# A change to a kernel

A Trainium2 kernel in raw Bass. Each change is traced through the code before it is run; then its result is given, and at the end why.

## The inputs

From the reference program:

~~~python
D_MODEL = 1024
BATCH = 1
SEQ = 2048
DEPTH = 1
HEAD_DIM = 64
N_HEADS_A = 8
N_KV_A = 2
N_HEADS_B = 8
D_A = N_HEADS_A * HEAD_DIM
D_KV_A = N_KV_A * HEAD_DIM
D_B = N_HEADS_B * HEAD_DIM
D_MIX = D_A + D_B
D_IN = D_A + 2 * D_KV_A + 3 * D_B
D_FF = 4 * D_MODEL
D_PLE = 256
GRID_W = 64
ROPE_THETA = 10000.0
ROPE_HALF = HEAD_DIM // 2
Q_BLOCK = 128
DILATED_PATTERNS = ((128, 1), (512, 4), (2048, 16))
N_BUCKETS = 32
MAX_DISTANCE = 1024
EPS = 1e-6
NEG_BIG = -1e30
kernel_name = "hymba_axial_gqa_dilated_swa_encoder_layer"
_drawn_inputs = setup_inputs
def setup_inputs(seed: int = 0) -> dict:
    key = jax.random.key(seed)
    ks = jax.random.split(key, 20)
    nrm = lambda k, shape, scale: jax.random.normal(k, shape, jnp.float32) * scale
    gain = lambda k, shape: 1.0 + 0.05 * jax.random.normal(k, shape, jnp.float32)
    return {
        "x": nrm(ks[0], (BATCH, SEQ, D_MODEL), 1.0),
        "p": nrm(ks[1], (DEPTH, BATCH, SEQ, D_PLE), 1.0),
        "w_in": nrm(ks[2], (DEPTH, D_MODEL, D_IN), D_MODEL ** -0.5),
        "g_attn_pre": gain(ks[3], (DEPTH, D_MODEL)),
        "g_q": gain(ks[4], (DEPTH, HEAD_DIM)),
        "g_k": gain(ks[5], (DEPTH, HEAD_DIM)),
        "g_out_a": gain(ks[6], (DEPTH, D_A)),
        "g_out_b": gain(ks[7], (DEPTH, D_B)),
        "w_out": nrm(ks[8], (DEPTH, D_MIX, D_MODEL), D_MIX ** -0.5),
        "g_attn_post": gain(ks[9], (DEPTH, D_MODEL)),
        "rel_bias": nrm(ks[10], (N_BUCKETS, N_HEADS_B), 0.5),
        "g_mlp_pre": gain(ks[11], (DEPTH, D_MODEL)),
        "w_ff1": nrm(ks[12], (DEPTH, D_MODEL, D_FF), D_MODEL ** -0.5),
        "w_ff2": nrm(ks[13], (DEPTH, D_FF, D_MODEL), D_FF ** -0.5),
        "g_mlp_post": gain(ks[14], (DEPTH, D_MODEL)),
        "g_ple": gain(ks[15], (DEPTH, D_MODEL)),
        "w_ple_gate": nrm(ks[16], (DEPTH, D_MODEL, D_MODEL), D_MODEL ** -0.5),
        "w_ple_proj": nrm(ks[17], (DEPTH, D_PLE, D_MODEL), D_PLE ** -0.5),
    }
def setup_inputs(seed=0):
    import zlib
    import numpy as np
    out = dict(_drawn_inputs(seed))
    spreads = {}
    factors = {'g_ple': 23.875}
    for name, (base, spread) in spreads.items():
        noise = np.random.default_rng([zlib.crc32(name.encode()), seed]).standard_normal(out[name].shape)
        drawn = base * np.exp(spread * noise) if base else spread * noise
        out[name] = __import__('jax').numpy.asarray(drawn.astype(out[name].dtype))
    for name, factor in factors.items():
        out[name] = (out[name] * factor).astype(out[name].dtype)
    return out
~~~

## The kernel

This version passes the check below. Parts that the changes do not touch are left out, as marked.

~~~python
import math
from contextlib import ExitStack
import numpy as np
import concourse.bass as bass
from concourse import mybir
from concourse.alu_op_type import AluOpType as ALU
F32 = mybir.dt.float32
F32R = mybir.dt.float32r
ACT = mybir.ActivationFunctionType
AXX = mybir.AxisListType.X
P = 128
D = 1024
S = 2048
HD = 64
NHA, NKV, NHB = 8, 2, 8
D_AB = 512
D_FF = 4096
KD = D // P
# ... lines 19 to 21 left out
RES = 4
SUB = S // RES
PAD = 16
EPS = 1e-6
NEG = -1e30
BANK = 512
# ... lines 28 to 37 left out
class Kit:
    def __init__(self, nc, ctx, phase):
        self.nc, self.ctx, self.phase = nc, ctx, phase
    def sb(self, name, shape, dt=F32, side=None):
        return self.ctx.enter_context(self.nc.sbuf_tensor(f"{self.phase}_{name}", shape, dt, side=side))
    def banks(self, n=8):
        return [self.ctx.enter_context(self.nc.psum_tensor(f"{self.phase}_bank{i}", [P, BANK], F32)) for i in range(n)]
    def sem(self, name):
        return self.ctx.enter_context(self.nc.semaphore(f"{self.phase}_{name}"))
    def sems(self, name, n):
        return [self.sem(f"{name}{i}") for i in range(n)]
class HeadInputs:
    NU = S // P
    VT = NU + RES * RES
    QK_DMAS, V_DMAS = 4, 1 + 2 * RES * (RES - 1)
# ... lines 53 to 55 left out
        self.q_in = k.sb("q_in", [P, self.NU, 2 * HD])
        self.k_in = k.sb("k_in", [P, self.NU, 2 * HD])
        self.v_in = k.sb("v_in", [P, self.VT, HD])
        self.t_near = k.sb("t_near", [P, TABLE_W - OWN_W])
        self.t_own = [k.sb(f"t_own{u}", [P, 7 * P]) for u in range(2)]
        self.qk_dma, self.v_dma, self.t_dma = k.sem("qk_dma"), k.sem("v_dma"), k.sem("t_dma")
    def load_qk(self, sp, h):
        for to, name in ((self.q_in, "qB"), (self.k_in, "kB")):
# ... lines 64 to 68 left out
    def load_v(self, sp, h):
        v_in, vB = self.v_in, self.scr["vB"]
# ... lines 71 to 81 left out
    def load_near(self, sp, h):
        a = self.scr["table"][bass.ds(h, 1), :, :]
        sp.dma_start(self.t_near[:].rearrange("p (v n) -> p v n", v=7),
                     bass.AP(a.tensor, a.offset + OWN_W + 2 * P - 1,
                             [[ROWS_W - 1, P], [P + 2 * PAD + P, 7], [1, P + 2 * PAD]])).then_inc(self.t_dma, 16)
# ... lines 87 to 112 left out
def project_phase(nc, x, w_in, g_pre, g_q, g_k, rope, ident_d, rel_bias, onehot, scr, step, ident):
# ... lines 114 to 125 left out
    with ExitStack() as ctx:
# ... lines 127 to 176 left out
        def _(sp):
# ... lines 178 to 180 left out
            sp.dma_start(ident[:], ident_d).then_inc(first_in, 16)
# ... lines 182 to 191 left out
            for row in (0, PAD + S):
                sp.dma_start(scr["vB"][row:row + PAD, :], zrow[:]).then_inc(pad_out, 16)
# ... lines 194 to 234 left out
        def _(pool):
# ... lines 236 to 247 left out
            with pool.Fori(0, NBLK // 2) as it:
                for c in range(2 * NCH):
# ... lines 250 to 260 left out
                    pool.tensor_tensor(w_sp[1][:, half, :], w_raw[:, slot, :], w_sp[0][:, half, :].bitcast(F32),
                                       ALU.subtract).then_inc(w_lo, 1)
        @block.tensor
        def _(pe):
            def turn(nb, t):
                pe.wait_ge(xn_done, nb * TT + t + 1)
                for half in range(2):
                    if not (isinstance(nb, int) and t == 0):
                        pe.wait_ge(lo_done, (nb * TT + t) * 2 + half - 1)
                    for j in range(4):
                        kk = 4 * half + j
                        mm = pe.transpose(tp[half][:, j * P:(j + 1) * P], xn[:, t % 2, kk * P:(kk + 1) * P], ident[:])
                    mm.then_inc(tp_done, 1)
# ... lines 274 to 277 left out
            with pe.Fori(0, NBLK // 2) as it:
                for u in range(2):
                    b = it * 2 + u
                    for i in range(NCH):
# ... lines 282 to 286 left out
                        first, last = k0 == 0, k0 + n_k == KD
# ... lines 288 to 313 left out
        def _(act):
# ... lines 315 to 319 left out
            def hi_part(nb, t, par):
                for half in range(2):
                    act.wait_ge(tp_done, (nb * TT + t) * 2 + half + 1)
                    act.activation(xT[par][0][:, 4 * half:4 * half + 4, t * P:(t + 1) * P],
                                   tp[half][:].rearrange("p (k n) -> p k n", k=4), ACT.Copy).then_inc(hi_done, 1)
# ... lines 325 to 329 left out
            with act.Fori(0, NBLK // 2) as it:
                for u in range(2):
                    b = it * 2 + u
                    for i in range(NCH):
# ... lines 334 to 369 left out
                        if i in BIAS_AT:
# ... lines 371 to 373 left out
                            act.activation(vec[:, j, :], bias_bank[j][0:NHB, 0:BIAS_W], ACT.Copy).then_inc(vec_done, 1)
# ... lines 375 to 379 left out
        def _(ve):
# ... lines 381 to 391 left out
            def lo_part(nb, t, par):
                for half in range(2):
                    at = (slice(None), slice(4 * half, 4 * half + 4), slice(t * P, (t + 1) * P))
                    ve.wait_ge(hi_done, (nb * TT + t) * 2 + half + 1)
                    ve.tensor_tensor(xT[par][1][at], tp[half][:].rearrange("p (k n) -> p k n", k=4),
                                     xT[par][0][at].bitcast(F32), ALU.subtract).then_inc(lo_done, 1)
# ... lines 398 to 420 left out
            def rotated(b, which, t):
                n, src, dst = ((NHA, qs, qo), (NKV, ks, ko))[which]
# ... lines 423 to 476 left out
def mixer_a_phase(nc, scr, step, ident, heads, w_ff2, w_late):
    NT = S // P
    G = NHA // NKV
    NC = 2 * G
    NR = 4
    with ExitStack() as ctx:
# ... lines 483 to 485 left out
        kT = [[k.sb(f"kT{g}{h}", [P, S], F32R) for h in range(2)] for g in range(NKV)]
        v_hl = k.sb("v_hl", [P, NT, NKV, 2 * HD], F32R)
        q_in = k.sb("q_in", [P, NHA * 2 * HD])
        qT = [k.sb(f"qT{g}", [P, G, P], F32R) for g in range(NKV)]
        prob = [k.sb(f"prob{u}", [P, G, S]) for u in range(2)]
        pT = [k.sb(f"pT{h}", [P, NR, BANK], F32R) for h in range(2)]
        oT = k.sb("oT", [P, 2, BANK])
# ... lines 493 to 502 left out
        rden = k.sb("rden", [P, G])
        factor = k.sb("factor", [P, 2, 2, G])
        score = ctx.enter_context(nc.psum_tensor("mixa_score", [P, 4 * BANK], F32))
        turned = [ctx.enter_context(nc.psum_tensor(f"mixa_turned{i}", [P, BANK], F32)) for i in range(2)]
        out_acc = [ctx.enter_context(nc.psum_tensor(f"mixa_out_acc{i}", [P, BANK], F32)) for i in range(2)]
        turn_banks = [turned[0][:], turned[1][:]] + [score[:, i * BANK:(i + 1) * BANK] for i in range(4)]
        k_in, v_dma, q_dma = k.sems("k_in", NT // 8), k.sem("v_dma"), k.sem("q_dma")
        wt_in, wt_done, wt_out = k.sem("wt_in"), k.sem("wt_done"), k.sem("wt_out")
        kt_done, kt_hi, kt_lo = k.sem("kt_done"), k.sem("kt_hi"), k.sem("kt_lo")
        v_hi, v_lo = k.sem("v_hi"), k.sem("v_lo")
# ... lines 513 to 516 left out
        o_done, fold_done, half_done, y_done = (k.sem(n) for n in ("o_done", "fold_done", "half_done", "y_done"))
        y_out = k.sems("y_out", 2)
        rows_out = k.sem("rows_out")
        set_done = k.sem("set_done")
# ... lines 521 to 532 left out
        def _(sp):
# ... lines 534 to 538 left out
            for j in range(NT // 4):
                sp.dma_start(k_raw[:, 4 * j:4 * j + 4, :], scr["kA"][j * BT:(j + 1) * BT, :].rearrange(
                    "(j p) c -> p j c", p=P)).then_inc(k_in[j // 2], 16)
            sp.dma_start(v_raw[:], scr["vA"].rearrange("(j p) c -> p j c", p=P)).then_inc(v_dma, 16)
            sp.wait_ge(qt_done, 2)
            load_q(slice(P, 2 * P))
            def store(g, row, count):
                sp.wait_ge(y_done, count)
                sp.dma_start(scr["yA"][row, g * G * HD:(g + 1) * G * HD], y_st[:, g, :]).then_inc(y_out[g], 16)
# ... lines 548 to 607 left out
            sp.wait_ge(y_out[0], 16 * (NT + 1))
            sp.wait_ge(y_out[1], 16 * (NT + 2))
            sp.wait_ge(q_dma, 32 * (NT + 2))
        @block.gpsimd
        def _(pool):
            pool.memset(pT[0][:, 2:4, :].bitcast(F32), 0.0).then_inc(set_done, 1)
            pool.memset(pT[1][:, 2:4, :].bitcast(F32), 0.0).then_inc(set_done, 1)
            pool.memset(heads.v_in[:, heads.NU:, :], 0.0)
            pool.memset(factor[:], 0.0).then_inc(set_done, 1)
            pool.memset(y_half[:], 0.0).then_inc(set_done, 1)
# ... lines 618 to 623 left out
            def merged(U, w):
                pool.wait_ge(exp_done, U * NC + NC)
                pool.wait_ge(row_done, U * 2 + 1)
                pool.tensor_tensor(below[:], nrow[:].unsqueeze(1).broadcast_to([P, 2, G]), nmax[:, w, :, :],
                                   ALU.subtract).then_inc(merge, 1)
# ... lines 629 to 635 left out
            def summed(count, slot, stored, step_at):
# ... lines 637 to 640 left out
                pool.wait_ge(y_out[slot], stored)
                pool.tensor_tensor(y_st[:, slot, :].rearrange("p (h d) -> p h d", h=G), parts[:, :, 0, :],
                                   parts[:, :, 1, :], ALU.add).then_inc(y_done, 1)
            def query_split(V, g):
# ... lines 645 to 650 left out
                pool.tensor_tensor(lower, q_raw[HD:P, :], lower.bitcast(F32), ALU.subtract).then_inc(qt_lo, 1)
                pool.wait_ge(qt_lo, V * 2)
            def block_sums(n, w):
                b11, b12, b21, b22, both, other = block_of
                if w == 0:
                    pool.wait_ge(wt_in, n * 64 + 64)
                    pool.tensor_tensor(both, b11, b22, ALU.add).then_inc(wt_done, 1)
                    pool.tensor_tensor(other, b12, b22, ALU.subtract).then_inc(wt_done, 1)
                else:
# ... lines 660 to 662 left out
                    pool.tensor_tensor(b11, b21, b11, ALU.subtract).then_inc(wt_done, 1)
# ... lines 664 to 697 left out
        def _(pe):
# ... lines 699 to 705 left out
            def scores(V, g, c):
                half, h = c // G, c % G
                if c == 0:
                    pe.wait_ge(qt_lo, 1 if isinstance(V, int) else V * 2)
# ... lines 710 to 730 left out
            def fold_out(count, half):
                pe.wait_ge(o_done, count)
# ... lines 733 to 738 left out
            for n in range(2 * NT // 4):
                g, j0 = n % 2, 4 * (n // 2)
                if n % 4 == 0:
                    pe.wait_ge(k_in[n // 4], 32)
# ... lines 743 to 752 left out
            pe.wait_ge(v_lo, 1)
            pe.wait_ge(set_done, 4)
# ... lines 755 to 783 left out
        def _(act):
            def query_hi(V, g, bank):
                act.wait_ge(qt_done, V + 1)
                act.activation(qT[g][:].rearrange("p h n -> p (h n)"), bank[:], ACT.Copy).then_inc(qt_raw, 1)
            def query_out(V, bank):
                act.wait_ge(qt_done, V + 1)
                act.wait_ge(qt_lo, V * 2 - 2)
                act.activation(q_raw, bank[:], ACT.Copy).then_inc(qt_raw, 1)
# ... lines 792 to 798 left out
            def sums_out(U, half):
                act.wait_ge(pv_done, U * NT + (half + 1) * NT // 2 + 4)
                act.activation(oT[:, half, :], out_acc[half][:], ACT.Copy).then_inc(o_done, 1)
            query_hi(0, 0, out_acc[0])
            query_hi(1, 1, out_acc[1])
            for n in range(2 * NT // 4):
                act.wait_ge(kt_done, n + 1)
                act.activation(kT[n % 2][0][:, (n // 2) * BANK:(n // 2 + 1) * BANK], turn_banks[n % 6], ACT.Copy
                               ).then_inc(kt_hi, 1)
            for c in range(NC - 1):
                exponential(0, 0, c)
                if c == G:
                    act.wait_ge(v_dma, 16)
                    act.activation(v_hl[:, :, :, 0:HD], v_raw[:].rearrange("p j (g d) -> p j g d", g=NKV), ACT.Copy
                                   ).then_inc(v_hi, 1)
            with act.Fori(0, NT) as it:
                for w in range(2):
                    U = it * 2 + w
                    for s in range(NT):
                        act.wait_ge(t_done, U * NT + s + 1)
                        act.wait_ge(pv_done, U * NT + s + 1)
                        act.activation(pT[0][:, s % NR, :], turned[s % 2][:], ACT.Copy).then_inc(hi_done, 1)
# ... lines 821 to 828 left out
                        if s == 7:
                            query_out(U + 2, out_acc[1])
# ... lines 831 to 834 left out
        def _(ve):
            def query_lo(V, g, bank):
                ve.wait_ge(qt_raw, V + 1)
                lower = qT[g][HD:P, :, :].rearrange("p h n -> p (h n)")
                ve.tensor_tensor(lower, bank[HD:P, :], lower.bitcast(F32), ALU.subtract).then_inc(qt_lo, 1)
            def maximum(V, par, c):
                ve.wait_ge(sc_done, V * NC + c + 1)
                ve.tensor_reduce(nmax[:, par, c // G, c % G:c % G + 1], score[:, 2 * (c % 2) * BANK:
                                                                             2 * (c % 2 + 1) * BANK],
                                 AXX, ALU.max, negate=True).then_inc(nm_done, 1)
            def output(count, slot, half):
                ve.wait_ge(fold_done, count)
                ve.tensor_tensor(y_half[:, half, :].rearrange("p (h d) -> p h d", h=G),
                                 out_acc[half][:].rearrange("p (h d) -> p h d", h=G),
                                 factor[:, slot, half, :].unsqueeze(2).broadcast_to([P, G, 2 * HD]), ALU.mult
                                 ).then_inc(half_done, 1)
            query_lo(0, 0, out_acc[0])
            query_lo(1, 1, out_acc[1])
            for n in range(2 * NT // 4):
                at = slice((n // 2) * BANK, (n // 2 + 1) * BANK)
                ve.wait_ge(kt_hi, n + 1)
                ve.tensor_tensor(kT[n % 2][1][:, at], turn_banks[n % 6], kT[n % 2][0][:, at].bitcast(F32),
                                 ALU.subtract).then_inc(kt_lo, 1)
            for c in range(NC):
                maximum(0, 0, c)
            ve.wait_ge(v_hi, 1)
            ve.tensor_tensor(v_hl[:, :, :, HD:2 * HD], v_raw[:].rearrange("p j (g d) -> p j g d", g=NKV),
                             v_hl[:, :, :, 0:HD].bitcast(F32), ALU.subtract).then_inc(v_lo, 1)
            with ve.Fori(0, NT) as it:
                for w in range(2):
                    U = it * 2 + w
                    for s in range(NT):
                        ve.wait_ge(hi_done, U * NT + s + 1)
                        ve.tensor_tensor(pT[1][:, s % NR, :], turned[s % 2][:], pT[0][:, s % NR, :].bitcast(F32),
                                         ALU.subtract).then_inc(lo_done, 1)
# ... lines 870 to 874 left out
                        if s == 5:
                            output(U * 2 + 1, 1 - w, 1)
                            ve.wait_ge(merge, U * MERGE + 3)
                            ve.reciprocal(rden[:], dsum[:]).then_inc(row_done, 1)
                        if s == 13:
                            ve.wait_ge(merge, U * MERGE + 4)
                            ve.wait_ge(y_done, U + 1)
                            output(U * 2 + 2, w, 0)
            output(4 * NT + 1, 1, 1)
def mixer_b_phase(nc, scr, step, ident, heads, feed, consts):
    NU = 16
    NK = 8
    VT = heads.VT
    WIDE = P + 2 * PAD
    SW = S + 2 * PAD
    SLOTS = 4
    with ExitStack() as ctx:
        k = Kit(nc, ctx, "mixb")
        q_in, k_in, v_in, t_near, t_own = heads.q_in, heads.k_in, heads.v_in, heads.t_near, heads.t_own
        kT = [[k.sb(f"kT{u}{h}", [P, SW], F32R) for h in range(2)] for u in range(2)]
        qT = [k.sb(f"qT{u}", [P, S], F32R) for u in range(2)]
        v_hl = [k.sb(f"v_hl{u}", [P, VT, 2 * HD], F32R) for u in range(2)]
        t_oth = [k.sb(f"t_oth{u}", [P, 6, P]) for u in range(2)]
        t_end = [k.sb(f"t_end{u}", [P, 3, RES, P]) for u in range(2)]
        prob = k.sb("prob", [P, SLOTS, 2 * BANK])
        pT = k.sb("pT", [P, 2, NK, 2, P], F32R)
        pre = k.sb("pre", [P, 2, BANK])
        pmax = k.sb("pmax", [P, SLOTS, 3])
        nmax = k.sb("nmax", [P, SLOTS])
        den = k.sb("den", [P, SLOTS])
        rden = k.sb("rden", [P, SLOTS])
        oT = k.sb("oT", [P, 2, 2 * P])
        y_part = k.sb("y_part", [P, 2, 2, 2 * P])
        y_st = k.sb("y_st", [P, 2, 4, HD])
# ... lines 909 to 915 stand in the diff
        pre_done, pre_raw, pre_hi, pre_lo, v_hi, v_lo = (k.sem(n) for n in ("pre_done", "pre_raw", "pre_hi", "pre_lo",
                                                                            "v_hi", "v_lo"))
        sc_done, add_done, nm_done, exp_done = (k.sem(n) for n in ("sc_done", "add_done", "nm_done", "exp_done"))
        t_done, hi_done, lo_done, pv_done = (k.sem(n) for n in ("t_done", "hi_done", "lo_done", "pv_done"))
        o_done, fold_done, y_done = (k.sem(n) for n in ("o_done", "fold_done", "y_done"))
        y_ready = k.sem("y_ready")
        y_out = k.sems("y_out", 2)
# ... lines 923 to 928 stand in the diff
        @block.sync
        def _(sp):
            def load_next(h, nxt):
                sp.wait_ge(pre_done, h * PRE + PRE)
                heads.load_qk(sp, nxt)
                sp.wait_ge(v_lo, h + 1)
                heads.load_v(sp, nxt)
# ... lines 936 to 940 left out
            def store(h, c):
                sp.wait_ge(y_ready, h * 16 + (4 * c + 7))
                a = scr["yB"][4 * c * P:4 * (c + 1) * P, bass.ds(h * HD, HD)]
                sp.dma_start(bass.AP(a.tensor, a.offset, [[D_AB, P], [P * D_AB, 4], [1, HD]]),
                             y_st[:, c % 2, :, :]).then_inc(y_out[c % 2], 16)
# ... lines 946 to 960 left out
            sp.wait_ge(y_out[0], 32 * NHB)
            sp.wait_ge(y_out[1], 32 * NHB - 16)
# ... lines 963 to 966 left out
            for s in y_out:
                sp.wait_ge(s, 32 * NHB + 16)
            sp.wait_ge(feed.const_in, feed.CONSTS)
            for s in feed.out_dma:
                sp.wait_ge(s, 32)
            sp.wait_ge(t_dma, 32 * (NHB + 1))
            sp.wait_ge(qk_dma, 16 * QK_DMAS * (NHB + 1))
# ... lines 974 to 992 stand in the diff
                    pool.tensor_copy(t_oth[par][:, 3 * i:3 * i + 3, :], near[:, v:v + 3, PAD:PAD + P]
                                     ).then_inc(t_done_pool, 1)
                sided = lambda e, r: t_end[par][:, e, r, PAD:P - PAD].rearrange("p (x s n) -> p x s n", s=2, n=PAD)
                for r in range(RES):
                    for x, z in ((0, r), (r + 1, RES)):
                        if x == z:
                            continue
                        v, to = 3 - r + x, x - (x > r)
                        a = near[:, v:v + z - x, 0:PAD]
                        both = bass.AP(a.tensor, a.offset, [[TABLE_W - OWN_W, P], [WIDE, z - x], [P + PAD, 2], [1, PAD]])
                        pool.tensor_copy(sided(1, r)[:, to:to + z - x, :, :], both).then_inc(t_done_pool, 1)
# ... lines 1004 to 1010 stand in the diff
                raw = pre[:, m % 2, :]
                pool.wait_ge(pre_raw, (h - 1) * PRE + (m + 1))
                pool.sem_inc(step, 1)
                at = slice(PAD * (m >= 4) + m % 4 * BANK, PAD * (m >= 4) + (m % 4 + 1) * BANK)
                hi = (qT[par] if m < 4 else kT[par][0])[:, at]
                pool.tensor_scalar(hi, raw, 1.0, 0.0, ALU.mult, ALU.add).then_inc(pre_hi, 1)
                pool.wait_ge(pre_hi, h * PRE + m + 1)
                if m < 4:
                    low = qT[par][HD:P, at]
                    pool.tensor_tensor(low, raw[HD:P, :], low.bitcast(F32), ALU.subtract).then_inc(pre_lo, 1)
                    pool.wait_ge(pre_lo, h * PRE + m + 1)
                else:
                    pool.tensor_tensor(kT[par][1][:, at], raw, hi.bitcast(F32), ALU.subtract).then_inc(pre_lo, 1)
            def split_values(h, par):
                pool.wait_ge(v_dma, h * (16 * V_DMAS) + 16 * V_DMAS)
                pool.sem_inc(step, 1)
                pool.tensor_scalar(v_hl[par][:, :, 0:HD], v_in[:], 1.0, 0.0, ALU.mult, ALU.add).then_inc(v_hi, 1)
                pool.wait_ge(v_hi, h + 1)
                pool.tensor_tensor(v_hl[par][:, :, HD:2 * HD], v_in[:], v_hl[par][:, :, 0:HD].bitcast(F32), ALU.subtract
                                   ).then_inc(v_lo, 1)
            def summed(h, e):
                pool.wait_ge(y_done, h * NU + (2 * e + 4))
                pool.sem_inc(step, 1)
                both = y_part[:, e % 2, :, :]
                pool.tensor_tensor(both[:, :, 0:P], both[:, :, 0:P], both[:, :, P:2 * P], ALU.add).then_inc(y_ready, 1)
                pool.wait_ge(y_ready, h * 16 + (2 * e + 4))
                if e % 2 == 0:
                    pool.wait_ge(y_out[e // 2 % 2], h * 32 + (e // 4 * 16 + 16))
# ... lines 1039 to 1044 stand in the diff
                    summed(h - 1, 7)
                    for m in range(PRE):
                        split_pre(h + 1, 1 - par, m)
                        if m % 2 == 1:
                            summed(h, m // 2)
                    split_values(h + 1, 1 - par)
                    summed(h, 4)
                    pool.wait_ge(t_dma, h * 32 + 64)
# ... lines 1053 to 1055 left out
                    summed(h, 5)
                    summed(h, 6)
            summed(NHB - 1, 7)
        def others(r):
            return [x for x in range(RES) if x != r]
        @block.tensor
        def _(pe):
# ... lines 1063 to 1075 stand in the diff
                if not (isinstance(N, int) and N < 2):
                    pe.wait_ge(add_done, N * 3 - 3)
                sc = score[n % 2]
                q = qT[par][:, n * P:(n + 1) * P]
                for part in range(2):
                    kt = kT[par][part]
                    main = kt[:, PAD:PAD + S].rearrange("p (r m) -> p r m", r=RES)
# ... lines 1083 to 1085 left out
                at = BANK + PAD
                runs = [x for x in ((0, r), (r + 1, RES)) if x[1] > x[0]]
                for a, z in runs:
                    for part in range(2):
                        t = kT[par][part][:, a * SUB + b * P:a * SUB + b * P + WIDE]
# ... lines 1091 to 1094 left out
            def turn(N, n):
                pe.wait_ge(exp_done, N + 1)
                for half in range(2):
                    if not (isinstance(N, int) and N == 0):
                        pe.wait_ge(lo_done, N * 2 + half - 1)
                    for j in range(0 if half else first_tile(n), 4):
                        c = 4 * half + j
                        mm = pe.transpose(turned[half][:, j * P:(j + 1) * P], prob[:, n % SLOTS, c * P:(c + 1) * P],
                                          ident[:])
                    mm.then_inc(t_done, 1)
            def values(N, h, par, n):
# ... lines 1106 to 1110 left out
                pe.wait_ge(y_done, N + 1)
                if 2 <= n < 2 + PRE:
                    pe.wait_ge(pre_raw, h * PRE + (n - 1))
                for c, vt in enumerate(tiles, c0):
                    mm = pe.matmul(out_acc[n % 2][:, 0:2 * P], v_hl[par][:, vt, :],
                                   pT[:, n % 2, c, :, :].rearrange("p h n -> p (h n)"), start=c == c0, stop=c == NK - 1)
                mm.then_inc(pv_done, 1)
            def fold_out(count, n):
                pe.wait_ge(o_done, count)
                for part in range(2):
# ... lines 1121 to 1134 stand in the diff
                    for n in range(NU):
                        N = h * NU + n
                        if n < NU - 2:
                            scores(N + 2, par, n + 2)
                        else:
                            if n == NU - 2:
                                pe.wait_ge(pre_lo, h * PRE + 2 * PRE)
                                pe.wait_ge(v_lo, h + 2)
                            scores(N + 2, 1 - par, n + 2 - NU)
                        if 2 <= n < 2 + PRE:
                            pe.wait_ge(y_done, N + 1)
                            prepare(h + 1, n - 2)
                        turn(N + 1, (n + 1) % NU)
                        fold_out(N + 1, n - 1)
                        values(N, h, par, n)
# ... lines 1150 to 1167 stand in the diff
                act.activation(p, p, ACT.Exp, bias=nmax[:, n % SLOTS:n % SLOTS + 1],
                               accum_out=den[:, n % SLOTS:n % SLOTS + 1]).then_inc(exp_done, 1)
            def turned_hi(N, n):
                for half in range(2):
                    act.wait_ge(t_done, N * 2 + half + 1)
                    j = 0 if half else first_tile(n)
                    act.activation(pT[:, n % 2, 4 * half + j:4 * half + 4, 0, :],
                                   turned[half][:, j * P:].rearrange("p (c n) -> p c n", n=P), ACT.Copy
                                   ).then_inc(hi_done, 1)
# ... lines 1177 to 1186 stand in the diff
                for par in range(2):
                    h = it * 2 + par
                    for n in range(NU):
                        N = h * NU + n
                        if 2 <= n < 2 + PRE:
                            pre_out(h + 1, n - 2)
                        turned_hi(N + 1, n + 1)
                        exponential(N + 2, n + 2)
# ... lines 1195 to 1214 stand in the diff
                sc, slot = score[n % 2], n % SLOTS
                c0, own = first_tile(n), first_own(n)
                wide = sc[:, BANK + PAD:2 * BANK - PAD].rearrange("p (x n) -> p x n", n=WIDE)
                e = sc[:, BANK:BANK + PAD]
                ends = bass.AP(e.tensor, e.offset, [[2 * BANK, P], [WIDE, RES], [1, 2 * PAD]])
                at_oth, at_end = BANK, BANK + 3 * P
                parts = ((prob[:, slot, c0 * P:BANK], sc[:, c0 * P:BANK],
                          t_own[par][:, (3 - b + own) * P:(7 - b + own - c0) * P]),
                         (prob[:, slot, at_oth:at_end].rearrange("p (x n) -> p x n", n=P), wide[:, :, PAD:PAD + P],
                          t_oth[par][:, 3 - r:6 - r, :]),
                         (prob[:, slot, at_end:].rearrange("p (x n) -> p x n", n=2 * PAD), ends,
                          t_end[par][:, edge, r, :].rearrange("p (x n) -> p x n", n=2 * PAD)))
# ... lines 1227 to 1233 left out
            def turned_lo(N, n):
                for half in range(2):
# ... lines 1236 to 1238 left out
                    ve.tensor_tensor(at[:, :, 1, :], turned[half][:, j * P:].rearrange("p (c n) -> p c n", n=P),
                                     at[:, :, 0, :].bitcast(F32), ALU.subtract).then_inc(lo_done, 1)
            def sums_of_two(N, n):
                at = slice(n % SLOTS - 1, n % SLOTS + 1)
                ve.wait_ge(exp_done, N + 1)
                ve.reciprocal(rden[:, at], den[:, at])
            def output(count, n):
# ... lines 1246 to 1259 stand in the diff
                    for n in range(NU):
                        N = h * NU + n
                        if n < NU - 2:
                            add_bias(N + 2, par, n + 2)
                        else:
                            if n == NU - 2:
                                ve.wait_ge(t_done_pool, h * T_COPIES + 2 * T_COPIES)
                            add_bias(N + 2, 1 - par, n + 2 - NU)
                        if n % 2 == 1:
                            ve.wait_ge(y_ready, h * 16 + (n // 2 * 2 + 1))
# ... lines 1270 to 1274 left out
def feed_phase(nc, x, w_ff2, w_tail, pT_d, scr, out, step, ident, feed):
# ... lines 1276 to 1290 left out
    before = lambda i: max([k for k in same(i) if k < i], default=max(same(i)) - NA)
# ... lines 1292 to 1310 left out
    with ExitStack() as ctx:
# ... lines 1312 to 1340 left out
        ple_done, ple_kept, prod_done, o_done = (k.sem(n) for n in ("ple_done", "ple_kept", "prod_done", "o_done"))
# ... lines 1342 to 1371 left out
        def _(sp):
# ... lines 1373 to 1401 left out
            def store_out(b, t):
                sp.wait_ge(o_done, b * 8 + (4 + t) + 3)
# ... lines 1404 to 1456 left out
        def _(pool):
            pool.sem_inc(c_lo, NCOMB)
            pool.sem_inc(o_done, 2)
# ... lines 1460 to 1466 left out
            def low(slot):
                pool.tensor_tensor(w_sp[slot][:, 1, :], w_raw[:, slot, :], w_sp[slot][:, 0, :].bitcast(F32),
                                   ALU.subtract).then_inc(w_lo, 1)
# ... lines 1470 to 1489 left out
        def _(pe):
            def turn(i, t):
                pe.wait_ge(xn_done, i + 1)
                for half in range(2):
                    if not (isinstance(i, int) and i == 0):
                        pe.wait_ge(lo_done, i * 2 + half - 1)
                    for j in range(4):
                        kk = 4 * half + j
                        mm = pe.transpose(tp[half][:, j * P:(j + 1) * P], xn[:, t % 2, kk * P:(kk + 1) * P], ident[:])
                    mm.then_inc(tp_done, 1)
            def chunk(C, slot, ready, kind, b, what, xs, end=False):
# ... lines 1501 to 1541 left out
                src = {"ple": pT}.get(kind, xs)
                freed = lambda t: dve_at(b) + (NA * (GROUPS - 1) + read_by(NP - 1 - t // 2, t % 2))
                first, last = pair == 0, pair == 3 or kind == "ple"
                for t in range(TT):
                    dst = fb[t % 2][:] if kind == "ple" else acc[t][:]
# ... lines 1547 to 1570 left out
            def first_out(t, n):
                dst = acc[2 * (t % 2) + n][:]
# ... lines 1573 to 1649 left out
        def _(act):
# ... lines 1651 to 1653 left out
            def kept(q):
                act.wait_ge(ple_done, (NBLK - 1) * 8 + q + 1)
                act.activation(kept_at(q), fb[q % 2][:], ACT.Copy).then_inc(ple_kept, 1)
# ... lines 1657 to 1690 left out
            def to_total(count, n, t, bank):
                act.wait_ge(acc_done, count)
                act.activation(total[:, t, n * BANK:(n + 1) * BANK], acc[bank][:], ACT.Copy).then_inc(ev_act, 1)
# ... lines 1694 to 1727 left out
            def body(b, u, end=False):
                def weight_hi(i):
# ... lines 1730 to 1732 left out
                    act.activation(w_sp[slot][:, 0, :], w_raw[:, slot, :], ACT.Copy).then_inc(w_hi_ff, 1)
                def mixed_hi(g, m):
                    act.wait_ge(s_step, step_at(b, g, m))
                    act.activation(mixed(0, m), sums[:], ACT.Copy).then_inc(c_hi, 1)
                def hidden_hi(g, j):
# ... lines 1738 to 1740 left out
                    if g == 0 and m < 2:
                        act.wait_ge(o_done, b * 8 + 2)
# ... lines 1743 to 1747 left out
                    act.activation(plain(0, half, m), part(m, half, half), ACT.Copy).then_inc(c_hi, 1)
                for i, c in enumerate(FF):
# ... lines 1750 to 1763 left out
                    if i == P_AT:
                        act.wait_ge(y_dma, b * 144 + (16 if end else 32 * TT + 16))
                        act.wait_ge(acc_done, acc_at(b) + (2 * NP * (GROUPS - 1) + 2))
                        act.activation(flat(0, 0, 1), y_in[:], ACT.Copy).then_inc(p_hi, 1)
# ... lines 1768 to 1801 left out
        def _(ve):
# ... lines 1803 to 1867 left out
            def body(b, u, end=False):
                def plain_lo(g, m, half):
                    ve.wait_ge(c_hi, comb_at(b, g) - NCOMB + ((P_OF if half else A_AT)(m) + 1))
                    ve.tensor_tensor(plain(1, half, m), part(m, half, half), plain(0, half, m).bitcast(F32), ALU.subtract).then_inc(c_lo, 1)
                def mixed_lo(g, m):
                    ve.wait_ge(c_hi, comb_at(b, g) - NCOMB + (S_OF(m) + 1))
                    ve.tensor_tensor(mixed(1, m), sums[:], mixed(0, m).bitcast(F32), ALU.subtract).then_inc(c_lo, 1)
                def mix(g, m):
# ... lines 1876 to 1882 left out
                    ve.tensor_tensor(sums[:, 4, :], a21, a11, ALU.subtract).then_inc(s_step, 1)
# ... lines 1884 to 1929 left out
                def outputs(n):
                    for t in range(TT):
# ... lines 1932 to 1943 left out
                        ve.tensor_tensor(total[at], fs[:, t % 2, :], (res if end else total)[at], ALU.add
                                         ).then_inc(o_done, 1)
# ... lines 1946 to 2016 left out
def layer(nc, rel_bias, onehot, x, w_in, rope, ident_d, w_ff2, w_tail, g_out, g_mlp_pre, g_ple,
# ... lines 2018 to 2021 left out
    scr = {n: nc.dram_tensor(f"scr_{n}", shape, F32, kind="Internal").ap() for n, shape in shapes.items()}
    NF1 = D_FF * D // (P * FeedInputs.CW)
    assert NSPLIT == w_tail.shape[0] - NF1
    with nc.semaphore("step") as step, ExitStack() as ctx:
        whole = Kit(nc, ctx, "layer")
        ident = whole.sb("ident", [P, P])
# ... lines 2028 to 2050 left out
~~~

## The check

Each version is built for the chip and then run in the instruction-level simulator with its race detector on. The run must end, and the outputs must be finite and agree with the reference within bounds. A version can fail by a data race, a semaphore race, a deadlock, NaN or inf, wrong values, a read of memory that it has not written, or a refusal by the build. The simulator fills memory that was never written with NaN and refuses most reads of bytes that still belong to an earlier tile.

## Change 1, to the kernel above

~~~diff
--- before.py
+++ after.py
@@ -909,7 +909,6 @@
         score = [ctx.enter_context(nc.psum_tensor(f"mixb_score{i}", [P, 2 * BANK], F32)) for i in range(2)]
         turned = [ctx.enter_context(nc.psum_tensor(f"mixb_turned{i}", [P, BANK], F32)) for i in range(2)]
         out_acc = [ctx.enter_context(nc.psum_tensor(f"mixb_out_acc{i}", [P, BANK], F32)) for i in range(2)]
-        pre_banks = [out_acc[0][:], out_acc[1][:]] + [score[i // 2][:, i % 2 * BANK:(i % 2 + 1) * BANK] for i in range(4)]
         set_done = k.sem("set_done")
         qk_dma, v_dma, t_dma = heads.qk_dma, heads.v_dma, heads.t_dma
         t_done_pool = k.sem("t_done_pool")
@@ -923,6 +922,8 @@
         QK_DMAS, V_DMAS = heads.QK_DMAS, heads.V_DMAS
         T_COPIES = 2 + 6 * (RES - 1)
         PRE = 8
+        ENTRY = (0, 4, 5, 6, 7, 1, 2, 3)
+        entry_bank = [(out_acc, turned, out_acc)[min(i // 2, 2)][i % 2][:] for i in range(PRE)]
         block = ctx.enter_context(nc.Block())
         first_tile = lambda n: int(n % RES in (0, RES - 1))
         first_own = lambda n: int(n % RES == RES - 1)
@@ -974,19 +975,11 @@
             sp.wait_ge(v_dma, 16 * V_DMAS * (NHB + 1))
         @block.gpsimd
         def _(pool):
-            for u in range(2):
+            def padding(u):
                 for h in range(2):
                     pool.memset(kT[u][h][:, 0:PAD].bitcast(F32), 0.0)
                     pool.memset(kT[u][h][:, PAD + S:SW].bitcast(F32), 0.0).then_inc(set_done, 1)
                 pool.memset(t_end[u][:], NEG).then_inc(set_done, 1)
-            for s in y_out:
-                pool.sem_inc(s, 16)
-            pool.memset(oT[:, 1, :], 0.0).then_inc(set_done, 1)
-            pool.memset(rden[:, SLOTS - 1:SLOTS], 0.0).then_inc(set_done, 1)
-            pool.memset(y_part[:, 1, :, :], 0.0).then_inc(set_done, 1)
-            pool.sem_inc(o_done, 1)
-            pool.sem_inc(y_done, 1)
-            pool.sem_inc(y_ready, 1)
             def tables(par):
                 near = t_near[:].rearrange("p (v n) -> p v n", v=7)
                 for i, v in enumerate((0, 4)):
@@ -1004,7 +997,8 @@
                         pool.tensor_copy(sided(0, r)[:, to:to + z - x, 1, :], near[:, v:v + z - x, PAD + P:WIDE]
                                          ).then_inc(t_done_pool, 1)
                         pool.tensor_copy(sided(2, r)[:, to:to + z - x, 0, :], a).then_inc(t_done_pool, 1)
-            pool.wait_ge(set_done, 9)
+            padding(0)
+            pool.wait_ge(set_done, 3)
             pool.wait_ge(t_dma, 32)
             tables(0)
             def split_pre(h, par, m):
@@ -1039,6 +1033,17 @@
                 pool.sem_inc(step, 1)
                 pool.tensor_tensor(y_st[:, e // 2 % 2, e % 2 * 2:e % 2 * 2 + 2, :], both[:, :, 0:HD], both[:, :, HD:P],
                                    ALU.add).then_inc(y_ready, 1)
+            split_values(0, 0)
+            padding(1)
+            for s in y_out:
+                pool.sem_inc(s, 16)
+            pool.memset(oT[:, 1, :], 0.0).then_inc(set_done, 1)
+            pool.memset(rden[:, SLOTS - 1:SLOTS], 0.0).then_inc(set_done, 1)
+            pool.memset(y_part[:, 1, :, :], 0.0).then_inc(set_done, 1)
+            pool.wait_ge(set_done, 9)
+            pool.sem_inc(o_done, 1)
+            pool.sem_inc(y_done, 1)
+            pool.sem_inc(y_ready, 1)
             with pool.Fori(0, NHB // 2) as it:
                 for par in range(2):
                     h = it * 2 + par
@@ -1063,13 +1068,17 @@
             def prepare(h, m):
                 if m == 0:
                     pe.wait_ge(qk_dma, h * (16 * QK_DMAS) + 16 * QK_DMAS)
-                first = isinstance(h, int)
-                if first and m >= 6:
-                    pe.wait_ge(pre_lo, m - 5)
                 src = q_in if m < 4 else k_in
                 for j in range(4):
-                    mm = pe.transpose(pre_banks[m % (6 if first else 2)][:, j * P:(j + 1) * P],
-                                      src[:, 4 * (m % 4) + j, :], ident[:])
+                    mm = pe.transpose(out_acc[m % 2][:, j * P:(j + 1) * P], src[:, 4 * (m % 4) + j, :], ident[:])
+                mm.then_inc(pre_done, 1)
+            def enter(i):
+                m = ENTRY[i]
+                if i >= 4:
+                    pe.wait_ge(pre_lo, (1, 2, 5, 6)[i - 4])
+                src = q_in if m < 4 else k_in
+                for j in range(4):
+                    mm = pe.transpose(entry_bank[i][:, j * P:(j + 1) * P], src[:, 4 * (m % 4) + j, :], ident[:])
                 mm.then_inc(pre_done, 1)
             def scores(N, par, n):
                 r, b = n // RES, n % RES
@@ -1121,14 +1130,19 @@
                     mm = pe.transpose(out_acc[n % 2][:, part * P:(part + 1) * P], oT[:, n % 2, part * P:(part + 1) * P],
                                       ident[:])
                 mm.then_inc(fold_done, 1)
-            for m in range(PRE):
-                prepare(0, m)
-            pe.wait_ge(set_done, 9)
-            pe.wait_ge(pre_lo, PRE)
+            pe.wait_ge(qk_dma, 16 * QK_DMAS)
+            for i in range(5):
+                enter(i)
+            pe.wait_ge(set_done, 3)
+            pe.wait_ge(pre_lo, 5)
             scores(0, 0, 0)
             scores(1, 0, 1)
+            for i in range(5, PRE):
+                enter(i)
+            turn(0, 0)
+            pe.wait_ge(pre_lo, PRE)
             pe.wait_ge(v_lo, 1)
-            turn(0, 0)
+            pe.wait_ge(set_done, 9)
             with pe.Fori(0, NHB // 2) as it:
                 for par in range(2):
                     h = it * 2 + par
@@ -1150,18 +1164,16 @@
             fold_out(NHB * NU + 1, NU - 1)
         @block.scalar
         def _(act):
-            def pre_hi_part(h, par, m):
-                act.wait_ge(pre_done, h * PRE + m + 1)
-                dst = qT[par][:, m * BANK:(m + 1) * BANK] if m < 4 else kT[par][0][:, PAD + (m - 4) * BANK:
-                                                                               PAD + (m - 3) * BANK]
-                act.activation(dst, pre_banks[m % 6], ACT.Copy).then_inc(pre_hi, 1)
+            def entry_hi(i):
+                m = ENTRY[i]
+                act.wait_ge(pre_done, i + 1)
+                dst = qT[0][:, m * BANK:(m + 1) * BANK] if m < 4 else kT[0][0][:, PAD + (m - 4) * BANK:
+                                                                           PAD + (m - 3) * BANK]
+                act.activation(dst, entry_bank[i], ACT.Copy).then_inc(pre_hi, 1)
             def pre_out(h, m):
                 act.wait_ge(pre_done, h * PRE + m + 1)
                 act.wait_ge(pre_lo, h * PRE + m - 1)
                 act.activation(pre[:, m % 2, :], out_acc[m % 2][:], ACT.Copy).then_inc(pre_raw, 1)
-            def value_hi(h, par):
-                act.wait_ge(v_dma, h * (16 * V_DMAS) + 16 * V_DMAS)
-                act.activation(v_hl[par][:, :, 0:HD], v_in[:], ACT.Copy).then_inc(v_hi, 1)
             def exponential(N, n):
                 act.wait_ge(nm_done, N + 1)
                 p = prob[:, n % SLOTS, first_tile(n) * P:]
@@ -1177,10 +1189,11 @@
             def sums_out(N, n):
                 act.wait_ge(pv_done, N + 1)
                 act.activation(oT[:, n % 2, :], out_acc[n % 2][:, 0:2 * P], ACT.Copy).then_inc(o_done, 1)
-            for m in range(PRE):
-                pre_hi_part(0, 0, m)
+            for i in range(6):
+                entry_hi(i)
             exponential(0, 0)
-            value_hi(0, 0)
+            entry_hi(6)
+            entry_hi(7)
             exponential(1, 1)
             turned_hi(0, 0)
             with act.Fori(0, NHB // 2) as it:
@@ -1195,20 +1208,17 @@
                         sums_out(N, n)
         @block.vector
         def _(ve):
-            def pre_lo_part(h, par, m):
-                ve.wait_ge(pre_hi, h * PRE + m + 1)
+            def entry_lo(i):
+                m = ENTRY[i]
+                ve.wait_ge(pre_hi, i + 1)
                 if m < 4:
                     at = slice(m * BANK, (m + 1) * BANK)
-                    low = qT[par][HD:P, at]
-                    ve.tensor_tensor(low, pre_banks[m % 6][HD:P, :], low.bitcast(F32), ALU.subtract).then_inc(pre_lo, 1)
+                    low = qT[0][HD:P, at]
+                    ve.tensor_tensor(low, entry_bank[i][HD:P, :], low.bitcast(F32), ALU.subtract).then_inc(pre_lo, 1)
                 else:
                     at = slice(PAD + (m - 4) * BANK, PAD + (m - 3) * BANK)
-                    ve.tensor_tensor(kT[par][1][:, at], pre_banks[m % 6], kT[par][0][:, at].bitcast(F32), ALU.subtract
+                    ve.tensor_tensor(kT[0][1][:, at], entry_bank[i], kT[0][0][:, at].bitcast(F32), ALU.subtract
                                      ).then_inc(pre_lo, 1)
-            def value_lo(h, par):
-                ve.wait_ge(v_hi, h + 1)
-                ve.tensor_tensor(v_hl[par][:, :, HD:2 * HD], v_in[:], v_hl[par][:, :, 0:HD].bitcast(F32), ALU.subtract
-                                 ).then_inc(v_lo, 1)
             def add_bias(N, par, n):
                 r, b = n // RES, n % RES
                 edge = 0 if b == 0 else 2 if b == RES - 1 else 1
@@ -1246,14 +1256,17 @@
                 ve.wait_ge(fold_done, count)
                 ve.tensor_scalar(y_part[:, n // 2 % 2, n % 2, :], out_acc[n % 2][:, 0:2 * P],
                                  rden[:, n % SLOTS:n % SLOTS + 1], None, ALU.mult).then_inc(y_done, 1)
-            for m in range(PRE):
-                pre_lo_part(0, 0, m)
+            for i in range(5):
+                entry_lo(i)
             ve.wait_ge(t_dma, 32)
             ve.wait_ge(t_done_pool, T_COPIES)
             add_bias(0, 0, 0)
+            entry_lo(5)
             add_bias(1, 0, 1)
-            value_lo(0, 0)
+            entry_lo(6)
+            entry_lo(7)
             turned_lo(0, 0)
+            ve.wait_ge(set_done, 9)
             with ve.Fori(0, NHB // 2) as it:
                 for par in range(2):
                     h = it * 2 + par
~~~

### Trace

1. Hunks in order.
 - `pre_banks` goes. `ENTRY` and `entry_bank` arrive.
 - Pool: `padding(u)` is split, with `padding(0)` first and `set_done` 3. After `tables(0)` come `split_values(0, 0)`, `padding(1)`, the `y_out` increments, three memsets, a wait for `set_done` 9, then increments of `o_done`, `y_done`, `y_ready`.
 - PE: `prepare` serves only later heads. `enter(i)` is new, and the prologue interleaves scores, entries and `turn(0, 0)`.
 - ACT: `entry_hi` replaces `pre_hi_part`, and `value_hi` goes.
 - DVE: `entry_lo` replaces `pre_lo_part`, `value_lo` goes, and a wait for `set_done` 9 is added before the loop.

2. Banks of `entry_bank`: i=0..7 give out_acc0, out_acc1, turned0, turned1, out_acc0, out_acc1, out_acc0, out_acc1, since `min(i // 2, 2)` is 2 from i=4. Does a transpose overwrite an unread bank? The waits are 1, 2, 5, 6 for i=4..7. Those counts mean entries 0, 1, 4, 5 are subtracted, and each `entry_lo` waits for its own `pre_hi`. Those are exactly the previous users of the banks, so ACT and DVE have both finished. Closed.

3. Are operands ready for `scores(0, 0, 0)` and `scores(1, 0, 1)`? `ENTRY` begins 0, 4, 5, 6, 7: query columns 0..511 and all four key blocks. `pre_lo` 5 covers both halves of each. Queries n=0 and 1 use columns 0..255. The pads of `kT[0]` come from `padding(0)`, and PE waits for `set_done` 3. The first memset of each pair carries no increment, but the following Pool memset does; the Trainium skill's PSUM page states that GpSimd's queue is strict FIFO, while its GPSIMD page warns only of cores reading another core's partitions. These memsets are partition-local. Closed.

4. `turn(0, 0)` writes turned0 and turned1, last used by entries 2 and 3. `pre_lo` 5 precedes it on PE. `fold_out(1, -1)` writes out_acc1 and `values(0, ...)` writes out_acc0; PE has waited for `pre_lo` 8, so entries 6 and 7 are out. Query blocks 1 to 3 are also complete before the loop's scores.

5. Can the prologue hang? DVE: lo 0..4, bias 0, lo 5, bias 1, lo 6, 7, `turned_lo`. ACT: hi 0..5, exp 0, hi 6, 7, exp 1, `turned_hi`. PE: enter 0..4, scores 0, 1, enter 5 (`pre_lo` 2), enter 6 (5), enter 7 (6), turn. Entry 7 needs lo 5, which needs bias 0, which needs score 0 and `t_done_pool` 20. Exp 0 needs only bias 0. Then hi 6 and 7 follow, bias 1 needs score 1, and turn needs exp 1. No printed wait points backwards.

6. Do `pre_hi` and `pre_lo` mix engines? ACT and DVE supply the first 8, Pool the rest. Pool's first split follows `pre_raw`, hence `pre_done` 9, hence PE's `prepare(1, 0)` after its wait for `pre_lo` 8. All earlier increments are ordered before Pool's.

7. Values: Pool waits `v_dma`, writes the high half, waits `v_hi` 1, writes the low half and raises `v_lo` to 1. PE waits for `v_lo` 1 before the loop. Both semaphores now have only Pool as incrementer. The added `step` increment has no printed waiter. The operations are the ones Pool already uses for later heads.

8. Memset readers. `oT[:, 1, :]` is read by `fold_out(1, -1)` after PE's `set_done` 9. `rden` slot 3 and `y_part[:, 1]` are touched by DVE after its own wait. The second padding buffers are also behind 9 on PE. `tables(1)` runs later on Pool. Data order is kept.

9. The initial credits need the same test. Formerly `o_done`, `y_done` and `y_ready` were raised before `tables(0)`. DVE's first `add_bias` waits `t_done_pool` 20, so every later DVE or ACT action followed those credits. Now they come after `pool.wait_ge(set_done, 9)`, in the order `o_done`, `y_done`, `y_ready`. PE and DVE wait only for `set_done` 9, which the last memset raises before any credit.

10. `o_done`: PE's `fold_out(1, -1)` waits for 1. ACT's first increment needs `pv_done` 1, which needs `values(0)`, issued after that fold on PE. Only Pool can meet this wait. `y_ready` has Pool alone as incrementer. `y_out`'s credit precedes Pool's `y_ready` increments, which the store waits for. These close.

11. `y_done`: PE's `values(0)` waits for `N + 1` = 1. Incrementers are Pool's credit and DVE's `output`, whose `y_done` follows a wait on `fold_done`. Can DVE's first arrive before Pool's? Chain: Pool raises `o_done`; PE folds and raises `fold_done` to 1; DVE's first output raises `y_done`. Nothing in that chain follows Pool's `y_done` instruction, which is only the next one in Pool's program. PE's wait at 1 can therefore be met by either increment.

12. Does DVE wait on something later before that output? The call's line is left out. `ve.wait_ge(y_ready, h * 16 + (n // 2 * 2 + 1))` runs only for odd n, first at n=1, where it guards reuse of `y_part` by the output of column n−1=0. The output of column −1 thus belongs to n=0; the `rden` slot 3 memset and PE's order `fold_out(N + 1, n - 1)` agree. At n=0 the printed waits before it are `add_bias(2)`, `set_done` 9 and the turned chain, none later than Pool's credit. The count therefore has two unordered sources at threshold 1, although the likely timing puts Pool first.

13. Weighing: banks, operands, memsets and prologue order hold, and no wrong value follows, since either arrival leaves `values(0)` writing out_acc0 safely. What remains is the moved `y_done` credit: its ordering through `t_done_pool` is lost, and the wait for 1 may be met by Pool or by DVE. A detector that compares ordering rather than timing would report a semaphore race. The forecast is that failure, with some doubt because the call line is unseen and Pool's two credits are adjacent.

Verdict before the run: it fails with a semaphore race (chance of passing: 36 in 100).

### Result

The version read memory that it had not written, or went out of bounds.

~~~text
RuntimeError: Attempt to read data for psum tensor mixb_score0 (id: 14) accessed memory that's potentially conflicting with
  - mixa_score (line 505, 
~~~

## Trying a fix

The message refuses a read of PSUM tensor `mixb_score0` (id 14), on bytes last held by `mixa_score`; 505 is that tensor's line, and the rest is cut. In `add_bias`, `ends` takes four runs of 32 at a step of 160: columns 0..31 through 480..511 of each score tensor's second bank. Three `WIDE` blocks, likely from `BANK + PAD`, fill only 16..495. Columns 0..15 and 496..511 were written by the old entry transposes through `pre_banks`, and `NEG` masked them. The new `entry_bank` moved these to `turned`. Both score tensors need finite data there before `add_bias`; entries 2 and 3 can supply it, drained by `pre_lo` 5. Separately, step 11's `y_done` race needs Pool's `y_done` credit before `o_done`.

~~~diff
--- before.py
+++ after.py
@@ -924,5 +924,6 @@
         PRE = 8
         ENTRY = (0, 4, 5, 6, 7, 1, 2, 3)
-        entry_bank = [(out_acc, turned, out_acc)[min(i // 2, 2)][i % 2][:] for i in range(PRE)]
+        entry_bank = ([out_acc[0][:], out_acc[1][:]] + [sc[:, BANK:2 * BANK] for sc in score]
+                      + [out_acc[i % 2][:] for i in range(4, PRE)])
         block = ctx.enter_context(nc.Block())
         first_tile = lambda n: int(n % RES in (0, RES - 1))
@@ -1042,6 +1043,6 @@
             pool.memset(y_part[:, 1, :, :], 0.0).then_inc(set_done, 1)
             pool.wait_ge(set_done, 9)
+            pool.sem_inc(y_done, 1)
             pool.sem_inc(o_done, 1)
-            pool.sem_inc(y_done, 1)
             pool.sem_inc(y_ready, 1)
             with pool.Fori(0, NHB // 2) as it:
~~~

Entries 2 and 3 fill the second bank of both score tensors, and PE's wait for `pre_lo` 5 orders ACT's and DVE's reads before the scores. The later entries stay in `out_acc`, so their waits hold. Pool's `y_done` credit now precedes `o_done`, the fold and DVE's first output. No memory or count is added. The remaining risk is an unseen score write or a fault after the first read. Chance of passing: 86 in 100.

The patched version passed the check.

The pass confirms that filling the second banks removes the refused read; entries 2 and 3 write the edges, which cures it, and PE already waited for `pre_lo` 5 before `scores`, so no wait is added. "moved these to `turned`" is inexact: positions 2 and 3 went there, 4 and 5 to `out_acc`. The `y_done` swap was not tested alone, so no run shows that it was needed; the patched version was not run on a chip.

## Why change 1 failed

The deciding rule is the check's: most reads of bytes that still belong to an earlier tile are refused. Before the change, the entry transposes through `pre_banks` gave the edges finite values. In the failing version no printed line writes them before `add_bias` reads them. The matmul lines of `scores` are left out, so the span 16..495 is inferred from `at = BANK + PAD` and the width of the three blocks.

The edge values remain dummies: `t_end` is filled with `NEG`, and `sided` covers only `PAD:P - PAD`, so the outer 16 at each end keep it. By the code a chip would likely only add `NEG` to old finite attention scores, so the objection looks like the checker's alone (not run).

The trace in hindsight. Steps 2 and 3 missed it. Step 2 asked whether an entry transpose overwrites an unread bank, and step 3 whether the operands of `scores(0, 0, 0)` were ready. Neither asked what the removed `score[i // 2][:, i % 2 * BANK:(i % 2 + 1) * BANK]` had been writing, so the columns that `ends` reads were never set beside those that `wide` spans. Step 13's summary that the banks hold, and that what remains is the moved `y_done` credit, was therefore false: the score banks had lost a writer, and the verdict named a fault that the message does not report. Step 5's "turn needs exp 1" is also false: `turn(0, 0)` waits for `exp_done` 1, which `exponential(0, 0)` meets. Its finding that the prologue does not hang is not affected.

The suspicion about `y_done` in steps 11 to 13 was reasoned from real lines, but no run tested it alone. In the failing version the printed lines order DVE's increment neither after PE's wait for 1 nor after Pool's credit, which that wait may count. The patched version does not have it: Pool raises `y_done` before `o_done`, and PE's fold, whose `fold_done` DVE's first output waits for, itself waits for `o_done`.

To carry over. When a change moves setup writes off a tensor, list the columns each later read covers against those the remaining writers fill, since masked edge columns may have been initialised only by the moved writes.
